# A change to a kernel

A Trainium2 kernel in raw Bass. Each change is traced through the code before it is run; then its result is given, and at the end why.

## The inputs

From the reference program:

~~~python
D_MODEL = 1024
BATCH = 1
SEQ = 1024
DEPTH = 1
D_MIX = D_MODEL
N_HEADS_A = 8
HEAD_DIM_A = 64
D_A = N_HEADS_A * HEAD_DIM_A
KV_RANK = 128
N_IDX_HEADS = 8
IDX_DIM = 32
TOPK_MAX = 256
Q_BLOCK = 128
N_POOL_GROUPS = 4
POOL_GROUP_DIM = 64
D_B = N_POOL_GROUPS * POOL_GROUP_DIM
POOL_WINDOWS = (2, 4, 8, 16)
D_C = D_MIX - D_A - D_B
CONV_WIDTH = 31
COL_Q = D_A
COL_KV = COL_Q + KV_RANK
COL_IQ = COL_KV + N_IDX_HEADS * IDX_DIM
COL_IK = COL_IQ + IDX_DIM
COL_IW = COL_IK + N_IDX_HEADS
COL_POOL = COL_IW + D_B
D_IN = COL_POOL + 2 * D_C
SPLIT_POINTS = (COL_Q, COL_KV, COL_IQ, COL_IK, COL_IW, COL_POOL)
N_EXPERTS = 16
N_EXPERT_GROUPS = 4
EXPERTS_PER_GROUP = N_EXPERTS // N_EXPERT_GROUPS
TOP_K = 2
D_EXPERT = 512
MOE_CHUNK = 2048
ALPHA = (2 * DEPTH) ** 0.25
BETA = (8 * DEPTH) ** -0.25
LN_EPS = 1e-5
kernel_name = "hymba_dsa_pool_conformer_groupmoe_deepnorm"
_drawn_inputs = setup_inputs
def setup_inputs(seed: int = 0) -> dict:
    key = jax.random.key(seed)
    ks = jax.random.split(key, 24)
    L = DEPTH
    nrm = lambda k, shape, s: jax.random.normal(k, shape, jnp.float32) * s
    return {
        "x": nrm(ks[0], (BATCH, SEQ, D_MODEL), 1.0),
        "w_in": nrm(ks[1], (L, D_MODEL, D_IN), D_MODEL ** -0.5),
        "kv_norm_g": 1.0 + nrm(ks[2], (L, KV_RANK), 0.02),
        "w_uk": nrm(ks[3], (L, N_HEADS_A, KV_RANK, HEAD_DIM_A), KV_RANK ** -0.5),
        "w_uv": nrm(ks[4], (L, N_HEADS_A, KV_RANK, HEAD_DIM_A), KV_RANK ** -0.5),
        "w_pool": nrm(ks[5], (L, N_POOL_GROUPS, POOL_GROUP_DIM, POOL_GROUP_DIM), POOL_GROUP_DIM ** -0.5),
        "pool_scale": 1.0 + nrm(ks[6], (L, D_B), 0.02),
        "conv_w": nrm(ks[7], (L, CONV_WIDTH, 1, D_C), CONV_WIDTH ** -0.5),
        "conv_b": nrm(ks[8], (L, D_C), 0.02),
        "conv_ln_g": 1.0 + nrm(ks[9], (L, D_C), 0.02),
        "conv_ln_b": nrm(ks[10], (L, D_C), 0.02),
        "w_o": nrm(ks[11], (L, D_MIX, D_MODEL), BETA * D_MIX ** -0.5),
        "ln1_g": 1.0 + nrm(ks[12], (L, D_MODEL), 0.02),
        "ln1_b": nrm(ks[13], (L, D_MODEL), 0.02),
        "router_w": nrm(ks[14], (D_MODEL, N_EXPERTS), D_MODEL ** -0.5),
        "router_bias": nrm(ks[15], (N_EXPERTS,), 0.01),
        "w_gate": nrm(ks[16], (L, N_EXPERTS, D_MODEL, D_EXPERT), D_MODEL ** -0.5),
        "w_up": nrm(ks[17], (L, N_EXPERTS, D_MODEL, D_EXPERT), D_MODEL ** -0.5),
        "w_down": nrm(ks[18], (L, N_EXPERTS, D_EXPERT, D_MODEL), BETA * D_EXPERT ** -0.5),
        "ln2_g": 1.0 + nrm(ks[19], (L, D_MODEL), 0.02),
        "ln2_b": nrm(ks[20], (L, D_MODEL), 0.02),
    }
def setup_inputs(seed=0):
    import zlib
    import numpy as np
    out = dict(_drawn_inputs(seed))
    spreads = {}
    factors = {'kv_norm_g': 8.0,
     'pool_scale': 12.993,
     'conv_b': 4.867,
     'conv_ln_g': 15.833,
     'conv_ln_b': 13.565,
     'ln2_g': 8.053,
     'ln2_b': 8.366}
    for name, (base, spread) in spreads.items():
        noise = np.random.default_rng([zlib.crc32(name.encode()), seed]).standard_normal(out[name].shape)
        drawn = base * np.exp(spread * noise) if base else spread * noise
        out[name] = __import__('jax').numpy.asarray(drawn.astype(out[name].dtype))
    for name, factor in factors.items():
        out[name] = (out[name] * factor).astype(out[name].dtype)
    return out
~~~

## The kernel

This version passes the check below. Parts that the changes do not touch are left out, as marked.

~~~python
from contextlib import ExitStack
import numpy as np
import concourse.bass as bass
from concourse import mybir
F32, F32R, I32, BF16 = mybir.dt.float32, mybir.dt.float32r, mybir.dt.int32, mybir.dt.bfloat16
ALU, ACT, AX = mybir.AluOpType, mybir.ActivationFunctionType, mybir.AxisListType
P = 128
S, D = 1024, 1024
NT, KT = S // P, D // P
HEADS, HD, RANK = 8, 64, 128
IHEADS, IDIM, TOPK = 8, 32, 256
FIRST_TOPK = TOPK // P
TAPS = 31
WINDOWS = (2, 4, 8, 16)
EXPERTS, GROUPS, PER_GROUP, DE = 16, 4, 4, 512
FT = DE // P
# ... lines 17 to 20 left out
TILES = 2 * S // P + EXPERTS - 1
# ... lines 22 to 71 left out
def attention_steps():
# ... lines 73 to 107 left out
    for p, (b, j) in enumerate(PAIRS):
# ... lines 109 to 133 left out
        if p == len(PAIRS) - 3:
            steps.append(("split", 0))
            for c in range(2):
                unit("cm", c, act=False, dve=True)
        if p == len(PAIRS) - 2:
            for c in range(2):
                steps.append(("csq", c))
            steps.append(("split", 1))
# ... lines 142 to 164 left out
def program(nc, a):
    ctx = ExitStack()
    with ctx:
# ... lines 168 to 212 left out
        xT_hi = at("xT_hi", [P, KT, S], F32R, R3)
        xT_lo = at("xT_lo", [P, KT, S], F32R, R3 + 32)
        w_raw = at("w_raw", [P, 2, KT, P], F32, R3 + 64)
        w_hi = at("w_hi", [P, 2, KT, P], F32R, R3 + 72)
        w_lo = at("w_lo", [P, 2, KT, P], F32R, R3 + 80)
# ... lines 218 to 220 left out
        mix = at("mix", [P, KT, S], F32, R3 + 32)
# ... lines 222 to 224 left out
        mix_hi = at("mix_hi", [P, KT, S], F32R, R1)
        mix_lo = at("mix_lo", [P, KT, S], F32R, 96)
        wo_hi = [at("wo_hi0", [P, KT, 512], F32R, 128), at("wo_hi1", [P, KT, 512], F32R, 148)]
        wo_lo = [at("wo_lo0", [P, KT, 512], F32R, 180), at("wo_lo1", [P, KT, 512], F32R, 164)]
# ... lines 229 to 235 left out
        raw = at("raw", [P, 6, 4 * DE], F32, SC)
        whi = at("whi", [P, 6, 4 * DE], F32R, 96)
        wlo = at("wlo", [P, 6, 4 * DE], F32R, 144)
        xg = at("xg", [P, D], F32, 192)
        xgT_hi = at("xgT_hi", [P, KT, P], F32R, 196)
        xgT_lo = at("xgT_lo", [P, KT, P], F32R, 200)
        silu = at("silu", [P, DE], F32, CST + 0.5)
        hid = at("hid", [P, DE], F32, CST + 2.5)
# ... lines 244 to 263 left out
        rw = sm[:, 290:418].rearrange("p (k e) -> p k e", k=KT)
# ... lines 265 to 276 left out
        tile_no = rt[:, 1308:1308 + TILES + 1]
        gate_of, row_no = rt[:, 1356:1372], rt[:, 1372:1373]
        spare_no, filled = rt[:, 1376:1376 + TILES + 1], rt[:, 1408:1408 + TILES + 1]
        ntile, cum, ones17 = (rt[:, 1440 + 17 * i:1457 + 17 * i] for i in range(3))
        thr8 = rt[:, 1492:1500]
        slot_row = at("slot_row", [P, 2 * NT, P], BF16, RT + 11)
        slot_col = at("slot_col", [P, 2 * NT, 2, TILES + 1], BF16, RT + 15)
        gate_col = at("gate_col", [P, 2 * NT, 3, TILES + 1], BF16, RT + 6)
        apart = at("apart", [P, 2 * NT, TILES + 1], BF16, RT + 9)
# ... lines 286 to 289 left out
        tile_b = at("tile_b", [P, TILES + 1], BF16, RT + 18)
# ... lines 291 to 295 left out
        ended_by = at("ended_by", [1, TILES + 1, EXPERTS], F32, CST + 1.5)[:]
        ones32 = rk[0:1, 0:TILES + 1]
        expert_row, live_row, fresh_row, loads_row = (rk[0:1, 96 + 32 * i:96 + 32 * i + TILES + 1] for i in range(4))
        tiles_used = rk[0:1, 60:61]
# ... lines 300 to 302 left out
        expert_of, fresh_of, loads_of = (tile_row[:, 32 * i:32 * i + TILES + 1] for i in range(3))
        last_tile, prev_tile = tile_row[:, 96:97], tile_row[:, 97:98]
        slot_token = at("slot_token", [P, TILES + 1], I32, END)
        slot_gate = at("slot_gate", [P, TILES + 1], F32, END + 0.125)
        idx_now = at("idx_now", [P, 1], I32, END + 0.25)
        idx_add = at("idx_add", [P, 1], I32, END + 0.3125)
        ps = ctx.enter_context(nc.psum_tensor("ps", [P, 8, 512], F32))
# ... lines 310 to 320 left out
        x1_d = nc.dram_tensor("x1_d", (P + S, D), F32, kind="Internal").ap()
        acc_d = nc.dram_tensor("acc_d", (P + S, D), F32, kind="Internal").ap()
# ... lines 323 to 346 left out
        ln_in, wo_hi_s, wo_lo_s, wo_mm = sem("ln_in"), sem("wo_hi_s"), sem("wo_lo_s"), sem("wo_mm")
        y1_set, stat, ln_sd, ln_scaled, x1_set = (sem(n) for n in ("y1_set", "stat", "ln_sd", "ln_scaled", "x1_set"))
        stat1, ln1_sd, ln1_gain = sem("stat1"), sem("ln1_sd"), sem("ln1_gain")
        x1_tr, x1T_set, x1_out = sem("x1_tr"), sem("x1T_set"), sem("x1_out")
        spare_rows, acc_out = sem("spare_rows"), sem("acc_out")
# ... lines 352 to 354 left out
        experts_set, places_set, rconst = sem("experts_set"), sem("places_set"), sem("rconst")
        hot_set, table_mm, table_set, idx0_set = (sem(n) for n in ("hot_set", "table_mm", "table_set", "idx0_set"))
        raw_in = [sem(f"raw_in{i}") for i in range(6)]
# ... lines 358 to 374 left out
        def x1_tile(t):
            return xa[:, t, :] if t < 4 else xb[:, t - 4, :]
# ... lines 377 to 391 left out
        def _(sp):
# ... lines 393 to 421 left out
            def stack(i):
                for part in range(4):
                    rows = slice(part * IDIM, (part + 1) * IDIM)
                    src = iqT_hi if part < 2 else iqT_lo
                    for h4 in range(4):
                        sp.dma_start(f32(stack_iq[rows, 4 * i + h4, :]), f32(src[h4 * IDIM:(h4 + 1) * IDIM, i, :])
# ... lines 428 to 439 left out
            for rows in (x1_d, acc_d):
                sp.dma_start(rows[0:P, :], a["x"][0, 0:P, :]).then_inc(spare_rows, 16)
            sp.wait_ge(masked_max, 2 * last_pair(5) + 2)
            for hf in range(2):
                for k in range(KT):
                    n = hf * KT + k
                    if n >= 4:
                        sp.wait_ge(wo_lo_s, n - 3)
                    kk = MIX_ORDER[k]
                    sp.dma_start(wo_raw[:, n % 4], a["w_o"][0, kk * P:(kk + 1) * P, hf * 512:(hf + 1) * 512]
                                 ).then_inc(wo_in[n % 4], 16)
            for hf in range(2):
                for t in range(NT):
                    n = hf * NT + t
                    if n >= 4:
# ... lines 455 to 489 stand in the diff
            if_fresh(TILES - 1, down)
            last_t = sp.value_load(last_tile, min_val=MIN_TILES - 1, max_val=TILES - 1)
            last_load = sp.value_load(loads_of[0:1, bass.ds(last_t, 1)], min_val=0, max_val=EXPERTS - 1)
            sp.wait_ge(gu_lo, last_load * 4 + 4)
            sp.dma_start(ln2_g[:], a["ln2_g"][0].partition_broadcast(P)).then_inc(ln2_in, 16)
            sp.dma_start(ln2_b[:], a["ln2_b"][0].partition_broadcast(P)).then_inc(ln2_in, 16)
            sp.wait_ge(y_out, last_t * 16 + 16)
            for t in range(NT):
                sp.dma_start(x1_tile(t), acc_d[(t + 1) * P:(t + 2) * P, :]).then_inc(acc_in[t], 16)
            for t in range(NT):
                sp.wait_ge(fin_done, t + 1)
                sp.dma_start(a["out"][0, t * P:(t + 1) * P, :], x1_tile(t)).then_inc(out_done, 16)
            sp.wait_ge(out_done, 16 * NT)
        @block.tensor
        def _(pe):
# ... lines 505 to 511 left out
            def unit(k, between):
# ... lines 513 to 518 left out
                if j is not None:
                    t0, n = COLS[j][2][i]
                    pe.wait_ge(w_lo_s, j + 1)
                    for kk in range(KT):
                        last = three(pe, out[:, 0:n], w_hi[:, j % 2, kk, :], w_lo[:, j % 2, kk, :],
                                     xT_hi[:, kk, t0:t0 + n], xT_lo[:, kk, t0:t0 + n], kk == 0, kk == KT - 1)
                        if scores and kk < KT - 1 and (kk + 1) * len(between) // KT > kk * len(between) // KT:
# ... lines 526 to 530 left out
                elif name == "mr":
                    pe.wait_ge(kv_rstd, 1)
                    for t in range(4):
                        last = pe.matmul(out[:, t * P:(t + 1) * P], rstd_kv[:, 4 * i + t:4 * i + t + 1].to_broadcast([P, P]),
                                         ident[:], start=True, stop=True)
                elif name == "key":
# ... lines 537 to 539 left out
                    half, j = divmod(i, 4)
                    last = pe.matmul(out, wuk[:, 2 * j:2 * j + 2, :].rearrange("p h d -> p (h d)"),
                                     cT[:, half * 512:(half + 1) * 512], start=True, stop=True)
# ... lines 543 to 567 left out
            for g in range(2 * NT):
                t, half = divmod(g, 2)
# ... lines 570 to 572 left out
                if half == 0:
# ... lines 574 to 576 left out
                for k in range(4):
                    kk = half * 4 + k
# ... lines 579 to 601 left out
            def projected(hf, t, i):
                k = MIX_ORDER[i]
                out = ps[:, t if hf == 0 else 4 + t % 4, :]
                return three(pe, out, mix_hi[:, k, t * P:(t + 1) * P], mix_lo[:, k, t * P:(t + 1) * P],
                             wo_hi[hf][:, k, :], wo_lo_at(hf, i), i == 0, i == KT - 1)
            for step in STEPS:
# ... lines 608 to 635 left out
                elif kind == "early":
# ... lines 637 to 639 left out
                    pe.wait_ge(wo_lo_s, i + 1)
# ... lines 641 to 695 left out
                elif kind == "cb":
                    _, c, r = step
                    pe.wait_ge(conv_n, 1)
                    for t in range(4):
                        last = pe.matmul(out[:, t * P:(t + 1) * P], crstd[:, 4 * c + t:4 * c + t + 1].to_broadcast([P, P]),
                                         ident[:], start=True, stop=True)
                    last.then_inc(ring_mm, 1)
            def x1_transposes(t):
                pe.wait_ge(x1_set, t + 1)
                for half in range(2):
                    if t:
                        pe.wait_ge(x1T_set, 2 * t + half - 1)
                    for k in range(4):
                        kk = half * 4 + k
                        last = pe.transpose(ps[:, half, k * P:(k + 1) * P], x1_tile(t)[:, kk * P:(kk + 1) * P], ident[:])
                    last.then_inc(x1_tr, 1)
            def logits(t):
                pe.wait_ge(x1T_set, 2 * t + 2)
                for k in range(KT):
                    last = pe.matmul(ps[:, 2, t * 16:(t + 1) * 16], x1T[k // 4][:, k % 4, t * P:(t + 1) * P], rw[:, k, :],
                                     start=k == 0, stop=k == KT - 1)
# ... lines 717 to 720 left out
            for i in range(KT):
                pe.wait_ge(wo_lo_s, i + 1)
                pe.wait_ge(mix_lo_s, i + 1)
                for t in range(4 if i < EARLY else 0, NT):
                    last = projected(0, t, i)
                    if i == KT - 1:
                        last.then_inc(wo_mm, 1)
            pe.wait_ge(route_in, 32)
            for t in range(NT):
                pe.wait_ge(y1_set, 4 + t % 4 + 1 if t < 4 else NT + t - 3)
                for i in range(KT):
                    if t == 0:
                        pe.wait_ge(wo_lo_s, KT + i + 1)
                    last = projected(1, t, i)
                last.then_inc(wo_mm, 1)
# ... lines 736 to 745 left out
            for t in range(NT):
                last = pe.matmul(ps[:, 6, 0:EXPERTS], ones_b[:], pick[:, t * 16:(t + 1) * 16], start=t == 0, stop=t == NT - 1)
# ... lines 748 to 753 left out
            for n in range(2 * NT):
                last = pe.matmul(ps[:, 4, 0:2 * (TILES + 1)], slot_row[:, n, :],
# ... lines 756 to 758 left out
            for n in range(2 * NT):
                last = pe.matmul(ps[:, 7, 0:3 * (TILES + 1)], slot_row[:, n, :],
                                 gate_col[:, n].rearrange("p c t -> p (c t)"), start=n == 0, stop=n == 2 * NT - 1)
            last.then_inc(gate_mm, 1)
            def xgT(t):
                pe.wait_ge(xg_in, t * 16 + 16)
                for k in range(KT):
                    last = pe.transpose(pair(2)[:, k * P:(k + 1) * P], xg[:, k::KT], ident[:])
                last.then_inc(xg_tr, 1)
            def loads(t):
                return pe.value_load(loads_of[0:1, bass.ds(t, 1)], min_val=0, max_val=EXPERTS - 1)
            def gate_up(t, loaded):
                pe.wait_ge(xgT_lo_s, t + 1)
                for n in range(4):
                    out = ps[:, n % 2, :]
                    pe.wait_ge(gu_lo, loaded * 4 + (n + 1))
                    for k in range(4):
                        kk = 4 * (n // 2) + k
                        last = three(pe, out, xgT_hi[:, kk, :], xgT_lo[:, kk, :], whi[:, n, k * DE:(k + 1) * DE],
                                     wlo[:, n, k * DE:(k + 1) * DE], kk == 0, kk == KT - 1)
                    last.then_inc(gu_used, 1)
            def down(t, loaded):
                pe.wait_ge(hT_lo_s, t + 1)
                if not (isinstance(t, int) and t == 0):
                    pe.wait_ge(y_set, t)
                for n in range(2):
                    pe.wait_ge(dn_lo, loaded * 2 + (n + 1))
                    for k in range(2):
                        for c in range(2):
                            col = k * D + c * 512
                            ft = 2 * n + k
                            last = three(pe, pair(1)[:, c * 512:(c + 1) * 512], hT_hi[:, ft, :], hT_lo[:, ft, :],
                                         whi[:, 4 + n, col:col + 512], wlo[:, 4 + n, col:col + 512],
                                         ft == 0, ft == FT - 1)
                    last.then_inc(dn_used, 1)
            def hidT(t):
                pe.wait_ge(hid_set, t + 1)
# ... lines 796 to 802 stand in the diff
            xgT(1)
            hidT(0)
            def tile(t):
                gate_up(t, loads(t))
                xgT(t + 1)
                down(t - 1, loads(t - 1))
                hidT(t)
            tile(1)
            with pe.Fori(2, TILES) as t:
                with pe.If(t <= last_t):
                    tile(t)
            down(last_t, loads(last_t))
        @block.scalar
        def _(act):
# ... lines 817 to 821 left out
            for g in range(2 * NT):
                t, half = divmod(g, 2)
# ... lines 824 to 826 left out
                act.copy(xT_hi[:, half * 4:half * 4 + 4, t * P:(t + 1) * P],
                         ps[:, g % 4, :].rearrange("p (k n) -> p k n", k=4)).then_inc(x_hi, 1)
            def unit(k):
# ... lines 830 to 832 left out
                src = unit_bank(k)
# ... lines 834 to 836 left out
                if name == "kv":
                    act.activation(sq[:, tok], src, ACT.Square).then_inc(kv_sq, 1)
                    act.copy(kvT[:, tok], src).then_inc(unit_act, 1)
                elif name == "ikw":
                    if i == 0:
                        act.wait_ge(x_tr, 2 * NT)
                    act.copy(iT[:, tok], src).then_inc(unit_act, 1)
# ... lines 844 to 846 left out
                elif name[:2] == "iq":
                    act.copy(iqT_hi[:, int(name[2]), t0 - 256:t0 - 256 + n], src[:, 0:n]).then_inc(unit_act, 1)
                elif name == "ms":
                    act.activation(rstd_kv[:], src[:, 0:NT], ACT.Sqrt, bias=eps).then_inc(unit_act, 1)
                elif name == "key":
                    half, j = divmod(i, 4)
                    act.activation(keyT[:, j, half * 512:(half + 1) * 512], src, ACT.Copy, scale=HD ** -0.5
                                   ).then_inc(unit_act, 1)
                elif name == "val":
                    act.copy(value[:, i, :], src).then_inc(unit_act, 1)
                elif name[:4] == "gate":
# ... lines 858 to 860 left out
                    act.activation(sig[:, int(name[4]), tok], src, ACT.Sigmoid).then_inc(unit_act, 1)
                elif name[:4] == "pool":
                    if name == "pool0" and i == 0:
                        act.wait_ge(unit_dve, seen(BY_DVE, UNITS.index(("mr", 1, None))))
                    act.copy(uT[:, int(name[4]), PAD_U + t0:PAD_U + t0 + n], src).then_inc(unit_act, 1)
                elif name[0] == "q":
                    act.copy(qT[:, int(name[1]), tok], src).then_inc(unit_act, 1)
# ... lines 868 to 883 left out
            def count(r):
                act.wait_ge(cand_set, r + 1)
                for i, b in enumerate(COUNT_ACT):
# ... lines 887 to 889 left out
                    act.activation(junk_act[:, 0:WIDTH[b]], bias[:, AT[b]:AT[b] + WIDTH[b]], ACT.Sign,
                                   bias=cands[r % 2][:, c:c + 1], scale=-1.0, accum_out=res[:, c:c + 1]
# ... lines 892 to 900 left out
            def mix_split(n):
                k = MIX_ORDER[n % KT]
                if n < KT:
# ... lines 904 to 911 left out
                if n == KT:
                    act.wait_ge(mix_lo_s, KT)
                act.wait_ge(wo_in[n % 4], 16 * (n // 4 + 1))
                act.copy(wo_hi[n // KT][:, k, :], wo_raw[:, n % 4]).then_inc(wo_hi_s, 1)
            for step in STEPS:
                kind = step[0]
                if kind in RING:
                    r = step[-1]
                    src = ps[:, 4 + (r + 2) % 3, :]
# ... lines 921 to 923 left out
                if kind == "rl_rep":
# ... lines 925 to 928 left out
                    act.copy(rlrep[RL_NO[b] % 2][:], rowsum[:, b * HEADS:(b + 1) * HEADS].unsqueeze(2).to_broadcast([P, HEADS, HD])
                             ).then_inc(rl_rep, 1)
                elif kind == "split":
# ... lines 932 to 939 left out
                elif kind == "exp":
# ... lines 941 to 945 left out
                    act.activation(row, row, ACT.Exp,
                                   bias=negmax[:, c:c + 1], scale=-1.0, accum_out=rowsum[:, c:c + 1]).then_inc(exped, 1)
                elif kind == "pt":
# ... lines 949 to 953 left out
                    act.copy(pT[:, no % PT_BUFS, 0:w], src[:, 0:w]).then_inc(ring_act, 1)
# ... lines 955 to 958 left out
                elif kind == "pw":
                    _, i, c, r = step
                    act.activation(mix[:, 4 + i, c * 512:(c + 1) * 512], src, ACT.Copy, scale=pscale[:, i:i + 1]
# ... lines 962 to 968 left out
                elif kind == "cv":
                    act.activation(crstd[:], src[:, 0:NT], ACT.Sqrt, bias=eps).then_inc(ring_act, 1)
# ... lines 971 to 974 left out
            for n in range(EARLY, 2 * KT):
# ... lines 976 to 978 left out
            def x1T_copy(t):
                for half in range(2):
                    act.wait_ge(x1_tr, 2 * t + half + 1)
                    act.copy(x1T[half][:, :, t * P:(t + 1) * P],
                             ps[:, half, :].rearrange("p (k n) -> p k n", k=4)).then_inc(x1T_set, 1)
# ... lines 984 to 998 left out
            act.wait_ge(wo_mm, 2 * NT)
            act.activation(aff, ps[:, 2, 0:128], ACT.Sigmoid).then_inc(aff_set, 1)
            def split(t, pieces, loaded):
                for n in pieces:
                    act.wait_ge(raw_in[n], loaded * 16 + 16)
                    if not (isinstance(t, int) and t == 0):
                        if n < 4:
                            act.wait_ge(gu_used, t * 4 + (n - 3))
                        else:
                            act.wait_ge(dn_used, t * 2 + (n - 5))
                    act.copy(whi[:, n, :], raw[:, n, :]).then_inc(gu_hi if n < 4 else dn_hi, 1)
            def split_new(t, pieces):
                fresh = act.value_load(fresh_of[0:1, bass.ds(t, 1)], min_val=0, max_val=1)
                with act.If(fresh == 1):
                    split(t, pieces, act.value_load(loads_of[0:1, bass.ds(t, 1)], min_val=0, max_val=EXPERTS - 1))
# ... lines 1014 to 1016 left out
                    act.wait_ge(gu_used, t * 4)
                act.copy(xgT_hi[:].rearrange("p k n -> p (k n)"), pair(2)).then_inc(xgT_hi_s, 1)
            def gated(t):
                act.wait_ge(gu_used, t * 4 + 4)
                if not (isinstance(t, int) and t == 0):
                    act.wait_ge(hid_set, t)
                act.activation(silu[:], ps[:, 0, :], ACT.Silu).then_inc(silu_set, 1)
            def h_hi_part(t):
                act.wait_ge(h_tr, t + 1)
                act.copy(hT_hi[:].rearrange("p f n -> p (f n)"), ps[:, 6, :]).then_inc(hT_hi_s, 1)
            def y_part(t):
                act.wait_ge(dn_used, t * 2 + 2)
# ... lines 1029 to 1037 stand in the diff
            x_hi_part(1)
            split_new(1, [3])
            h_hi_part(0)
            split(0, (4, 5), 0)
            def tile(t):
                split_new(t + 1, range(3))
                gated(t)
                x_hi_part(t + 1)
                split_new(t + 1, [3])
                y_part(t - 1)
                h_hi_part(t)
                split_new(t, (4, 5))
            tile(1)
            with act.Fori(2, TILES) as t:
# ... lines 1052 to 1057 left out
            for t in range(NT):
                norm(t, x1_tile(t), eps2)
        @block.vector
        def _(dve):
            own = [0]
            def link(ins):
                own[0] += 1
                ins.then_inc(dve_chain, 1)
                dve.wait_ge(dve_chain, own[0])
# ... lines 1067 to 1083 left out
            for g in range(2 * NT):
                t, half = divmod(g, 2)
                if g == NT:
                    w_split(0)
                part = (slice(None), slice(half * 4, half * 4 + 4), slice(t * P, (t + 1) * P))
# ... lines 1089 to 1092 left out
            def unit(k):
# ... lines 1094 to 1103 left out
                src = ps[:, 4 + k % 4, :]
                t0, n = COLS[j][2][i] if j is not None else (i * 512, 512)
                if name[:2] == "iq":
                    part = (slice(None), int(name[2]), slice(t0 - 256, t0 - 256 + n))
                    dve.wait_ge(unit_act, seen(BY_ACT, k))
                    dve.tensor_tensor(iqT_lo[part], src[:, 0:n], f32(iqT_hi[part]), ALU.subtract).then_inc(unit_dve, 1)
                elif name == "mr":
                    dve.wait_ge(unit_mm, k + 1)
                    dve.scalar_tensor_tensor(cT[:, t0:t0 + n], kvT[:, t0:t0 + n], kvg, src, ALU.mult, ALU.mult
                                             ).then_inc(unit_dve, 1)
                elif name == "iwT":
                    dve.wait_ge(unit_mm, k + 1)
                    dve.tensor_scalar(iw[:, 4 * i:4 * i + 4, :],
                                      src.rearrange("p (t c) -> p t c", t=4)[:, :, IDIM:IDIM + IHEADS],
                                      (IHEADS * IDIM) ** -0.5, None, ALU.mult).then_inc(unit_dve, 1)
                elif name[0] == "a":
# ... lines 1120 to 1124 left out
                    dve.tensor_tensor(hpad[:, ti, PAD_H + t0:PAD_H + t0 + n], src, sig[:, ti, t0:t0 + n], ALU.mult
                                      ).then_inc(unit_dve, 1)
            def index(u):
# ... lines 1128 to 1136 left out
                if h == IHEADS - 1:
                    c = COLUMN[b]
                    dve.wait_ge(idx_sum, u + 1)
                    dve.tensor_reduce(top_score[:, c:c + 1], acc, AX.X, ALU.max, apply_absolute_value=True
# ... lines 1141 to 1152 left out
            for b in BLOCKS:
                c = COLUMN[b]
                dve.memset(thr[:, c:c + 1], float(WIDTH[b] - (TOPK if b in COUNT_DVE else 2 * TOPK)))
# ... lines 1156 to 1161 left out
            for r in range(ROUNDS):
                step, now, then = 2.0 ** -r, cands[r % 2], cands[(r + 1) % 2]
                dve.tensor_scalar(floor, spot, -step / 2 if r + 1 < ROUNDS else -step, None, ALU.add)
                for i, b in enumerate(COUNT_DVE):
# ... lines 1166 to 1168 left out
                    dve.tensor_scalar(junk_dve[:, 0:WIDTH[b]], bias[:, AT[b]:AT[b] + WIDTH[b]], now[:, c:c + 1], 0.0,
                                      ALU.is_lt, ALU.add, accum_out=res[:, c:c + 1]).then_inc(counted_dve, 1)
                if rest:
                    item(*rest.pop(0))
                elif taps < TAPS_PE:
# ... lines 1174 to 1176 left out
                    dve.tensor_tensor(diag[:, taps:taps + n, :], unit_diag.unsqueeze(1).to_broadcast([P, n, P]),
                                      convw[:, taps:taps + n].unsqueeze(2).to_broadcast([P, n, P]), ALU.mult
# ... lines 1179 to 1192 left out
            def choose(b, k):
# ... lines 1194 to 1196 left out
                if k == 0:
                    link(dve.tensor_scalar(A, x, hi[:, c:c + 1], 0.0, ALU.is_gt, ALU.add, accum_out=need[:, c:c + 1]))
                elif k == 1:
                    link(dve.tensor_scalar(need[:, c:c + 1], need[:, c:c + 1], -1.0, float(TOPK), ALU.mult, ALU.add))
                elif k == 2:
                    link(dve.scalar_tensor_tensor(T, x, lo[:, c:c + 1], A, ALU.is_ge, ALU.subtract))
# ... lines 1203 to 1210 left out
            def wo_split(n):
                k = MIX_ORDER[n % KT]
                if n < KT:
# ... lines 1214 to 1217 left out
                dve.tensor_tensor(wo_lo_at(n // KT, n % KT), wo_raw[:, n % 4], f32(wo_hi[n // KT][:, k, :]), ALU.subtract
                                  ).then_inc(wo_lo_s, 1)
            for step in STEPS:
                kind = step[0]
                if kind in RING:
                    r = step[-1]
                    src = ps[:, 4 + (r + 2) % 3, :]
# ... lines 1225 to 1229 left out
                elif kind == "split":
                    wo_split(step[1])
                elif kind == "qk":
                    _, b, j = step
                    for h in (2 * j, 2 * j + 1):
# ... lines 1235 to 1250 left out
                        dve.tensor_tensor_reduce(out=probs_at(u)[:, 0:WIDTH[b]], in0=scores_at(u, WIDTH[b]),
                                                 in1=bias[:, AT[b]:AT[b] + WIDTH[b]], scale=-1.0, scalar=3.0e38,
                                                 op0=ALU.add, op1=ALU.min, accum_out=negmax[:, col:col + 1]
                                                 ).then_inc(masked_max, 1)
                elif kind == "pt":
# ... lines 1256 to 1259 left out
                    dve.tensor_copy(pT[:, no % PT_BUFS, 0:w], src[:, 0:w]).then_inc(ring_dve, 1)
# ... lines 1261 to 1265 left out
                elif kind == "rl":
# ... lines 1267 to 1269 left out
                    dve.tensor_tensor(part, part, src.rearrange("p (j n) -> p j n", j=4), ALU.mult).then_inc(ring_dve, 1)
                elif kind == "cm":
                    _, c, r = step
                    for i in range(2):
                        ch = conv[:, i, c * 512:(c + 1) * 512]
                        dve.tensor_tensor(ch, ch, src, ALU.subtract).then_inc(ring_dve if i else conv_c, 1)
# ... lines 1276 to 1278 left out
                elif kind == "cb":
                    _, c, r = step
                    dve.wait_ge(conv_sq, 4)
                    for i in range(2):
                        ch = conv[:, i, c * 512:(c + 1) * 512]
                        dve.tensor_tensor(ch, ch, src, ALU.mult).then_inc(ring_dve if i else conv_n, 1)
            def first_norm(t):
                x, mean, sd = x1_tile(t), mv1[:, t, 0:1], sd1[:, t:t + 1]
# ... lines 1287 to 1295 left out
                dve.scalar_tensor_tensor(x, x, sd, ln_b[:], ALU.mult, ALU.add).then_inc(x1_set, 1)
# ... lines 1297 to 1313 left out
            for n in range(EARLY, 2 * KT):
                wo_split(n)
            for n in range(2 * NT):
                hf, t = divmod(n, NT)
                y = x1_tile(t)[:, hf * 512:(hf + 1) * 512]
                dve.wait_ge(wo_mm, n + 1)
                dve.wait_ge(xr_in[n % 4], 16 * (n // 4 + 1))
                out = ps[:, t if hf == 0 else 4 + t % 4, :]
                dve.scalar_tensor_tensor(y, x_res[:, n % 4], ALPHA, out, ALU.mult, ALU.add).then_inc(y1_set, 1)
                if hf:
                    dve.wait_ge(y1_set, n + 1)
# ... lines 1325 to 1332 left out
            link(dve.tensor_tensor(score3, aff3, rbias.unsqueeze(1).to_broadcast([P, NT, EXPERTS]), ALU.add))
# ... lines 1334 to 1337 left out
            link(dve.tensor_reduce(gs, pairs, AX.X, ALU.max))
            gs3, gv3 = gs.rearrange("p (t g) -> p t g", t=NT), gv.rearrange("p (t g) -> p t g", t=NT)
            fg3 = first_g.rearrange("p (t g) -> p t g", t=NT)
            def first_best(values, weights, scratch, onehot, n):
                wide = [P, NT, n]
                link(dve.tensor_reduce(top, values, AX.X, ALU.max))
                link(dve.tensor_tensor(scratch, values, top.unsqueeze(2).to_broadcast(wide), ALU.is_equal))
                link(dve.tensor_tensor(scratch, scratch, weights.unsqueeze(1).to_broadcast(wide), ALU.mult))
                link(dve.tensor_reduce(top, scratch, AX.X, ALU.max))
                link(dve.tensor_tensor(onehot, scratch, top.unsqueeze(2).to_broadcast(wide), ALU.is_equal))
            first_best(gs3, w4, gv3, fg3, GROUPS)
            link(dve.tensor_scalar(first_g, first_g, BIG, -BIG, ALU.mult, ALU.add))
            link(dve.tensor_tensor(masked.rearrange("p (n c) -> p n c", c=PER_GROUP), s4,
                                   first_g.unsqueeze(2).to_broadcast([P, NT * GROUPS, PER_GROUP]), ALU.add))
            masked3, pick3 = masked.rearrange("p (t e) -> p t e", t=NT), onehot_tmp.rearrange("p (t e) -> p t e", t=NT)
            oh3 = [oh.rearrange("p (t e) -> p t e", t=NT) for oh in (oh1, oh2)]
            first_best(masked3, w16, pick3, oh3[0], EXPERTS)
            link(dve.scalar_tensor_tensor(masked, oh1, -BIG, masked, ALU.mult, ALU.add))
            first_best(masked3, w16, pick3, oh3[1], EXPERTS)
            for oh, g_ in ((oh3[0], ga), (oh3[1], gb)):
                link(dve.tensor_tensor(pick3, aff3, oh, ALU.mult))
                link(dve.tensor_reduce(g_, pick3, AX.X, ALU.add))
            dve.tensor_tensor(pick[:], oh1, oh2, ALU.add).then_inc(oh_set, 1)
            link(dve.tensor_tensor(gsum, ga, gb, ALU.add))
            link(dve.reciprocal(gsum, gsum))
            dve.scalar_tensor_tensor(gate_of[:, 0:NT], ga, 1.0 / ALPHA, gsum, ALU.mult, ALU.mult)
            link(dve.scalar_tensor_tensor(gate_of[:, NT:2 * NT], gb, 1.0 / ALPHA, gsum, ALU.mult, ALU.mult))
            dve.wait_ge(count_mm, 1)
# ... lines 1366 to 1371 stand in the diff
                                          ps[:, 7, 0:P].rearrange("p (t e) -> p t e", t=NT), ALU.mult, ALU.add))
            link(dve.tensor_tensor(oh12.rearrange("p (i n) -> p i n", i=2), oh12.rearrange("p (i n) -> p i n", i=2),
                                   masked.unsqueeze(1).to_broadcast([P, 2, P]), ALU.mult))
            link(dve.tensor_reduce(slotf, oh12.rearrange("p (n e) -> p n e", e=EXPERTS), AX.X, ALU.add))
            dve.tensor_scalar(slot_i, slotf, -1.0, None, ALU.add).then_inc(places_set, 1)
            dve.wait_ge(places_set, 1)
            dve.tensor_scalar(row_i, slot_i, P - 1, None, ALU.bitwise_and)
# ... lines 1379 to 1397 stand in the diff
            link(dve.tensor_tensor(apart[:], tile_b[:].unsqueeze(1).to_broadcast(wide),
                                   col_b[:].unsqueeze(2).to_broadcast(wide), ALU.subtract))
            dve.tensor_scalar(slot_col[:, :, 0, :], apart[:], 0.0, row_no, ALU.is_equal, ALU.mult)
            dve.scalar_tensor_tensor(slot_col[:, :, 1, :], apart[:], 0.0, base_b[:].unsqueeze(2).to_broadcast(wide),
                                     ALU.is_equal, ALU.mult).then_inc(hot_set, 1)
            for i in range(3):
                part = gate_b[:, i, :]
                link(dve.tensor_copy(part, gate_of))
                if i < 2:
                    link(dve.tensor_tensor(gate_of, gate_of, part, ALU.subtract))
            dve.wait_ge(table_mm, 1)
            n = TILES + 1
            link(dve.tensor_copy(spare_no, ps[:, 4, 0:n]))
# ... lines 1411 to 1416 stand in the diff
                                                gate_b[:, i, :].unsqueeze(2).to_broadcast(wide), ALU.is_equal, ALU.mult)
            last.then_inc(gate_hot, 1)
            def gate_table():
                dve.wait_ge(gate_mm, 1)
                dve.wait_ge(table_set, 1)
                link(dve.tensor_copy(filled, ps[:, 7, 0:n]))
                link(dve.tensor_tensor(filled, filled, ps[:, 7, n:2 * n], ALU.add))
                dve.tensor_tensor(slot_gate[:], filled, ps[:, 7, 2 * n:3 * n], ALU.add).then_inc(gates_set, 1)
                dve.wait_ge(gates_set, 1)
            def split(pieces, loaded):
                for n in pieces:
                    if n < 4:
                        dve.wait_ge(gu_hi, loaded * 4 + (n + 1))
                    else:
                        dve.wait_ge(dn_hi, loaded * 2 + (n - 3))
                    dve.tensor_tensor(wlo[:, n, :], raw[:, n, :], f32(whi[:, n, :]), ALU.subtract
                                      ).then_inc(gu_lo if n < 4 else dn_lo, 1)
            def split_new(t, pieces):
                fresh = dve.value_load(fresh_of[0:1, bass.ds(t, 1)], min_val=0, max_val=1)
                with dve.If(fresh == 1):
                    split(pieces, dve.value_load(loads_of[0:1, bass.ds(t, 1)], min_val=0, max_val=EXPERTS - 1))
            def x_lo_part(t):
                dve.wait_ge(xgT_hi_s, t + 1)
                dve.tensor_tensor(xgT_lo[:].rearrange("p k n -> p (k n)"), pair(2),
                                  f32(xgT_hi[:]).rearrange("p k n -> p (k n)"), ALU.subtract).then_inc(xgT_lo_s, 1)
            def hidden(t):
                dve.wait_ge(silu_set, t + 1)
                if not (isinstance(t, int) and t == 0):
                    dve.wait_ge(h_tr, t)
                dve.scalar_tensor_tensor(hid[:], silu[:], slot_gate[:, bass.ds(t, 1)], ps[:, 1, :], ALU.mult, ALU.mult
                                         ).then_inc(hid_set, 1)
            def h_lo_part(t):
                dve.wait_ge(hT_hi_s, t + 1)
                dve.tensor_tensor(hT_lo[:].rearrange("p f n -> p (f n)"), ps[:, 6, :],
                                  f32(hT_hi[:]).rearrange("p f n -> p (f n)"), ALU.subtract).then_inc(hT_lo_s, 1)
# ... lines 1452 to 1460 stand in the diff
            split_new(1, [3])
            h_lo_part(0)
            split((4, 5), 0)
            def tile(t):
                split_new(t + 1, range(3))
                hidden(t)
                x_lo_part(t + 1)
                split_new(t + 1, [3])
                h_lo_part(t)
                split_new(t, (4, 5))
            tile(1)
            with dve.Fori(2, TILES) as t:
# ... lines 1473 to 1475 left out
            for t in range(NT):
                dve.wait_ge(acc_in[t], 16)
                norm_stats(t, x1_tile(t), t and (t - 1, x1_tile(t - 1), pair(2)))
            norm_gain(NT - 1, x1_tile(NT - 1), pair(2))
        @block.gpsimd
        def _(pool):
# ... lines 1482 to 1489 left out
            for b in range(FIRST_TOPK):
                diag = bias[:, AT[b] + b * P:AT[b] + (b + 1) * P]
                pool.affine_select(diag, diag, [[-1, P]], ALU.is_ge, -BIG, 0, 1).then_inc(tri_set, 1)
            for i, b in enumerate(BLOCKS):
                diag = bias[:, AT[b] + b * P:AT[b] + (b + 1) * P]
                pool.wait_ge(bound, i + 1)
                pool.affine_select(diag, diag, [[-1, P]], ALU.is_ge, -3.0e38, 0, 1).then_inc(masked_s, 1)
# ... lines 1497 to 1501 left out
            def link(ins):
                own[0] += 1
                ins.then_inc(pool_chain, 1)
                pool.wait_ge(pool_chain, own[0])
            def tap(w):
                src, by = hpad[:, 1, w:w + S], convw[:, TAPS + w:TAPS + w + 1]
                if w == 0:
                    pool.tensor_scalar(conv[:, 1, :], src, by, convb[:, 1:2], ALU.mult, ALU.add).then_inc(conv1, 1)
                else:
                    pool.wait_ge(conv1, w)
                    pool.tensor_scalar(tapped[:], src, by, None, ALU.mult).then_inc(conv1_mul, 1)
# ... lines 1513 to 1545 left out
            pool.wait_ge(y1_set, 2 * NT)
            pool.iota(w4, [[-1, GROUPS]], GROUPS, 0, **small).then_inc(rconst, 1)
            pool.iota(w16, [[-1, EXPERTS]], EXPERTS, 0, **small)
            pool.iota(thr8, [[P, NT]], 0, 0, **small)
            pool.memset(ntile[:, 0:1], 0.0)
            pool.memset(ones17, 1.0)
            pool.memset(ones32, 1.0)
# ... lines 1553 to 1555 left out
            pool.iota(tile_no, [[1, TILES + 1]], 0, 0, **small)
            pool.iota(tile_b[:], [[1, TILES + 1]], 0, 0, **small)
# ... lines 1558 to 1560 left out
            pool.affine_select(tri_b[:], tri_b[:], [[1, P]], ALU.is_ge, 0.0, 0, -1).then_inc(rconst, 1)
            pool.wait_ge(table_set, 1)
            pool.tensor_copy(idx_now[:], slot_token[:, 0:1]).then_inc(idx0_set, 1)
            pool.wait_ge(x1_out, 16 * NT)
            pool.wait_ge(spare_rows, 32)
            pool.wait_ge(idx0_set, 1)
            pool.indirect_dma_start(xg[:], None, x1_d, bass.IndirectOffsetOnAxis(ap=idx_now[:], axis=0)
                                    ).then_inc(xg_in, 16)
            def fetch(t):
                pool.wait_ge(xg_tr, t)
                pool.tensor_copy(idx_now[:], slot_token[:, bass.ds(t, 1)]).then_inc(idx_set, 1)
                pool.wait_ge(x1_out, 16 * NT)
                pool.wait_ge(idx_set, t)
                pool.indirect_dma_start(xg[:], None, x1_d, bass.IndirectOffsetOnAxis(ap=idx_now[:], axis=0)
                                        ).then_inc(xg_in, 16)
            def add_rows(t):
                if isinstance(t, int) and t == 0:
                    pool.wait_ge(acc_out, 16 * NT)
                else:
                    pool.wait_ge(y_out, t * 16)
                pool.tensor_copy(idx_add[:], slot_token[:, bass.ds(t, 1)]).then_inc(idx_add_set, 1)
                pool.wait_ge(idx_add_set, t + 1)
                pool.wait_ge(y_set, t + 1)
# ... lines 1584 to 1589 stand in the diff
            add_rows(0)
            with pool.Fori(4, TILES + 1) as t:
                with pool.If(t <= last_t + 1):
                    fetch(t)
                    add_rows(t - 3)
            add_rows(pool.value_load(prev_tile, min_val=MIN_TILES - 2, max_val=TILES - 2))
            add_rows(last_t)
            pool.wait_ge(ln2_in, 32)
            def add_b(t):
                pool.wait_ge(ln_scaled, t + 1)
                pool.tensor_tensor(x1_tile(t), x1_tile(t), ln2_b[:], ALU.add).then_inc(fin_done, 1)
            for t in range(NT):
                add_b(t)
_INS = ["x", "w_in", "kv_norm_g", "w_uk", "w_uv", "w_pool", "pool_scale", "conv_w", "conv_b", "conv_ln_g",
        "conv_ln_b", "w_o", "ln1_g", "ln1_b", "router_w", "router_bias", "w_gate", "w_up", "w_down", "ln2_g", "ln2_b"]
# ... lines 1605 to 1616 left out
~~~

## The check

Each version is built for the chip and then run in the instruction-level simulator with its race detector on. The run must end, and the outputs must be finite and agree with the reference within bounds. A version can fail by a data race, a semaphore race, a deadlock, NaN or inf, wrong values, a read of memory that it has not written, or a refusal by the build. The simulator fills memory that was never written with NaN and refuses most reads of bytes that still belong to an earlier tile.

## Change 1, to the kernel above

~~~diff
--- before.py
+++ after.py
@@ -455,35 +455,37 @@
                         sp.wait_ge(y1_set, n - 3)
                     sp.dma_start(x_res[:, n % 4], a["x"][0, t * P:(t + 1) * P, hf * 512:(hf + 1) * 512]
                                  ).then_inc(xr_in[n % 4], 16)
-            for t in range(NT):
-                sp.wait_ge(x1_set, t + 1)
-                sp.dma_start(x1_d[(t + 1) * P:(t + 2) * P, :], x1_tile(t)).then_inc(x1_out, 16)
-                sp.dma_start(acc_d[(t + 1) * P:(t + 2) * P, :], x1_tile(t)).then_inc(acc_out, 16)
-            sp.wait_ge(experts_set, 1)
             def expert(t):
                 return sp.value_load(expert_of[0:1, bass.ds(t, 1)], min_val=0, max_val=EXPERTS - 1)
+            def weights(name, e):
+                return a[name][0].rearrange("e (p k) n -> e p (k n)", p=P)[bass.ds(e, 1)].rearrange("e p n -> (e p) n")
             def gate_up(e, loaded):
                 for n, (w, half) in enumerate((("w_gate", 0), ("w_up", 0), ("w_gate", 1), ("w_up", 1))):
                     if loaded is not None:
                         sp.wait_ge(gu_lo, loaded * 4 + (n + 1))
-                    src = a[w][0].rearrange("e (p k) n -> e p (k n)", p=P)[
-                        bass.ds(e, 1), :, half * 4 * DE:(half + 1) * 4 * DE]
-                    sp.dma_start(raw[:, n, :], src.rearrange("e p n -> (e p) n")).then_inc(raw_in[n], 16)
+                    sp.dma_start(raw[:, n, :], weights(w, e)[:, half * 4 * DE:(half + 1) * 4 * DE]).then_inc(raw_in[n], 16)
             def down(e, loaded):
                 for n in range(2):
                     if loaded is not None:
                         sp.wait_ge(dn_lo, loaded * 2 + (n + 1))
-                    src = a["w_down"][0].rearrange("e (p k) n -> e p (k n)", p=P)[
-                        bass.ds(e, 1), :, n * 4 * DE:(n + 1) * 4 * DE]
-                    sp.dma_start(raw[:, 4 + n, :], src.rearrange("e p n -> (e p) n")).then_inc(raw_in[4 + n], 16)
+                    sp.dma_start(raw[:, 4 + n, :], weights("w_down", e)[:, n * 4 * DE:(n + 1) * 4 * DE]
+                                 ).then_inc(raw_in[4 + n], 16)
+            for t in range(NT):
+                if t == NT - 1:
+                    sp.wait_ge(wo_lo_s, 2 * KT)
+                    sp.wait_ge(y1_set, 2 * NT)
+                    sp.wait_ge(wo_mm, 2 * NT)
+                    gate_up(0, None)
+                sp.wait_ge(x1_set, t + 1)
+                sp.dma_start(x1_d[(t + 1) * P:(t + 2) * P, :], x1_tile(t)).then_inc(x1_out, 16)
+                sp.dma_start(acc_d[(t + 1) * P:(t + 2) * P, :], x1_tile(t)).then_inc(acc_out, 16)
+            down(0, None)
+            sp.wait_ge(experts_set, 1)
             def if_fresh(t, load):
                 fresh = sp.value_load(fresh_of[0:1, bass.ds(t, 1)], min_val=0, max_val=1)
                 with sp.If(fresh == 1):
                     load(expert(t), sp.value_load(loads_of[0:1, bass.ds(t - 1, 1)], min_val=0, max_val=EXPERTS - 1))
-            e = expert(0)
-            gate_up(e, None)
             if_fresh(1, gate_up)
-            down(e, None)
             with sp.Fori(2, TILES) as t:
                 if_fresh(t, gate_up)
                 if_fresh(t - 1, down)
@@ -796,7 +798,7 @@
                 for f in range(FT):
                     last = pe.transpose(ps[:, 6, f * P:(f + 1) * P], hid[:, f::FT], ident[:])
                 last.then_inc(h_tr, 1)
-            pe.wait_ge(table_set, 1)
+            pe.wait_ge(experts_set, 1)
             last_t = pe.value_load(last_tile, min_val=MIN_TILES - 1, max_val=TILES - 1)
             xgT(0)
             gate_up(0, 0)
@@ -1029,9 +1031,9 @@
                 if not (isinstance(t, int) and t == 0):
                     act.wait_ge(y_out, t * 16)
                 act.copy(ysb[:], pair(1)).then_inc(y_set, 1)
+            split(0, range(4), 0)
             act.wait_ge(experts_set, 1)
             last_t = act.value_load(last_tile, min_val=MIN_TILES - 1, max_val=TILES - 1)
-            split(0, range(4), 0)
             x_hi_part(0)
             split_new(1, range(3))
             gated(0)
@@ -1366,6 +1368,7 @@
             link(dve.tensor_tensor(over, ps[:, 6, 0:EXPERTS].unsqueeze(2).to_broadcast([P, EXPERTS, NT]),
                                    thr8.unsqueeze(1).to_broadcast([P, EXPERTS, NT]), ALU.is_gt))
             link(dve.tensor_reduce(ntile[:, 1:], over, AX.X, ALU.add))
+            link(dve.tensor_scalar(ntile[:, 1:2], ntile[:, 1:2], 1.0, None, ALU.max))
             link(dve.tensor_tensor_scan(cum, ones17, ntile, 0.0, ALU.mult, ALU.add))
             dve.wait_ge(rank_mm, 1)
             link(dve.scalar_tensor_tensor(masked3, cum[:, 0:EXPERTS].unsqueeze(1).to_broadcast([P, NT, EXPERTS]), float(P),
@@ -1379,19 +1382,6 @@
             link(dve.tensor_scalar(col_i, slot_i, 7, None, ALU.logical_shift_right))
             dve.tensor_copy(row_b[:], row_i)
             link(dve.tensor_copy(col_b[:], col_i))
-            link(dve.tensor_tensor(ended_by, tile_no[0:1, :].unsqueeze(2).to_broadcast([1, TILES + 1, EXPERTS]),
-                                   cum[0:1, 1:].unsqueeze(1).to_broadcast([1, TILES + 1, EXPERTS]), ALU.is_ge))
-            link(dve.tensor_reduce(expert_row, ended_by, AX.X, ALU.add))
-            link(dve.tensor_scalar(live_row, expert_row, float(EXPERTS), 0.0, ALU.is_lt, ALU.add, accum_out=tiles_used))
-            link(dve.tensor_tensor(fresh_row[:, 1:], expert_row[:, 1:], expert_row[:, :TILES], ALU.is_gt))
-            link(dve.memset(fresh_row[:, 0:1], 1.0))
-            link(dve.tensor_tensor(fresh_row, fresh_row, live_row, ALU.mult))
-            link(dve.tensor_tensor_scan(loads_row, ones32, fresh_row, -1.0, ALU.mult, ALU.add))
-            dve.tensor_scalar(expert_of, expert_row, float(EXPERTS - 1), None, ALU.min)
-            dve.tensor_copy(fresh_of, fresh_row)
-            dve.tensor_copy(loads_of, loads_row)
-            dve.tensor_scalar(prev_tile, tiles_used, -2.0, None, ALU.add)
-            dve.tensor_scalar(last_tile, tiles_used, -1.0, None, ALU.add).then_inc(experts_set, 1)
             hot, wide = [P, 2 * NT, P], [P, 2 * NT, TILES + 1]
             dve.tensor_tensor(slot_row[:], place_b[:].unsqueeze(1).to_broadcast(hot), row_b[:].unsqueeze(2).to_broadcast(hot),
                               ALU.is_equal)
@@ -1411,6 +1401,19 @@
             link(dve.tensor_tensor(filled, spare_no, ps[:, 4, n:2 * n], ALU.add))
             link(dve.tensor_scalar(spare_no, filled, 0.0, row_no, ALU.is_equal, ALU.mult))
             dve.tensor_tensor(slot_token[:], spare_no, filled, ALU.add).then_inc(table_set, 1)
+            link(dve.tensor_tensor(ended_by, tile_no[0:1, :].unsqueeze(2).to_broadcast([1, TILES + 1, EXPERTS]),
+                                   cum[0:1, 1:].unsqueeze(1).to_broadcast([1, TILES + 1, EXPERTS]), ALU.is_ge))
+            link(dve.tensor_reduce(expert_row, ended_by, AX.X, ALU.add))
+            link(dve.tensor_scalar(live_row, expert_row, float(EXPERTS), 0.0, ALU.is_lt, ALU.add, accum_out=tiles_used))
+            link(dve.tensor_tensor(fresh_row[:, 1:], expert_row[:, 1:], expert_row[:, :TILES], ALU.is_gt))
+            link(dve.memset(fresh_row[:, 0:1], 1.0))
+            link(dve.tensor_tensor(fresh_row, fresh_row, live_row, ALU.mult))
+            link(dve.tensor_tensor_scan(loads_row, ones32, fresh_row, -1.0, ALU.mult, ALU.add))
+            dve.tensor_scalar(expert_of, expert_row, float(EXPERTS - 1), None, ALU.min)
+            dve.tensor_copy(fresh_of, fresh_row)
+            dve.tensor_copy(loads_of, loads_row)
+            dve.tensor_scalar(prev_tile, tiles_used, -2.0, None, ALU.add)
+            dve.tensor_scalar(last_tile, tiles_used, -1.0, None, ALU.add).then_inc(experts_set, 1)
             dve.wait_ge(hot_set, 1)
             for i in range(3):
                 last = dve.scalar_tensor_tensor(gate_col[:, :, i, :], apart[:], 0.0,
@@ -1452,9 +1455,9 @@
             last_t = dve.value_load(last_tile, min_val=MIN_TILES - 1, max_val=TILES - 1)
             split([0], 0)
             gate_table()
-            split([1, 2], 0)
+            split([1], 0)
             x_lo_part(0)
-            split([3], 0)
+            split([2, 3], 0)
             split_new(1, range(3))
             hidden(0)
             x_lo_part(1)
@@ -1584,6 +1587,7 @@
                 pool.sem_inc(add_ready, 1)
                 pool.indirect_dma_start(acc_d, bass.IndirectOffsetOnAxis(ap=idx_add[:], axis=0), ysb[:], None,
                                         compute_op=ALU.add).then_inc(y_out, 16)
+            pool.wait_ge(experts_set, 1)
             last_t = pool.value_load(last_tile, min_val=MIN_TILES - 1, max_val=TILES - 1)
             for t in range(1, 4):
                 fetch(t)
~~~

### Trace

1. The hunks, in order.
   - SP: `gate_up(0, None)` is issued at `t == NT - 1` behind waits on `wo_lo_s`, `y1_set` and `wo_mm`. `down(0, None)` follows the x1 stores. Both precede `experts_set`. The helper `weights` is new, and `expert(0)` is no longer read.
   - PE: the wait before `last_tile` changes from `table_set` to `experts_set`.
   - ACT: `split(0, range(4), 0)` moves ahead of `experts_set`.
   - DVE: `ntile[:, 1:2]` gets a max with 1. The expert-row block moves behind `table_set`. The first splits regroup as [0], [1], [2, 3].
   - Pool: a wait on `experts_set` is added before `last_tile`.

2. Is tile 0 always expert 0's? `ntile[:, 0:1]` is 0 and `ntile[:, 1:]` holds the sixteen counts, so column 1 is expert 0. After the max, `cum[1] >= 1`. At tile 0 no `cum[1:]` entry is <= 0, so `expert_row[0] = 0`. `fresh_row[0]` is 1 times live 1, and the scan from -1.0 gives `loads_row[0] = 0`. The hardcoded expert 0 with load index 0 agrees. The new op takes an fp32 column and an immediate on VectorE, and it is itself linked, so the scan sees its result.

3. Can the forced tile overflow `TILES` = 16 + 15 = 31? With expert 0 empty, the other fifteen experts need at most floor((2048 + 15·127)/128) = 30 tiles. The forced tile makes 31. With expert 0 used, the bound is floor((2048 + 16·127)/128) = 31. Both fit, and the total never goes down, so a lower bound on tiles still holds.

4. What does an empty tile 0 compute? `filled` is 0 in each of its slots, so `spare_no` becomes `row_no` and the tokens name spare rows 0 to 127. Those rows of `x1_d` and `acc_d` are filled from `x`, and Pool waits `spare_rows` at 32. The gates are zero, so the add changes no output row. The start offsets come from the same raised `cum`, so the later tiles agree with it.

5. `weights` gives [16, 128, 4096] for each name: 1024 × 512 as (p k) n with k = 8 for gate and up, and 512 × 1024 with k = 4 for down. Selecting one expert leaves [128, 4096], and the half slices are 2048 columns, equal to `4 * DE`. The bytes are the same as in the old form. With `e = 0`, `bass.ds(0, 1)` is a constant slice.

6. Does the early weight load overwrite live data? `raw` is [P, 6, 2048] F32, 8 KiB per piece. Pieces 0 to 3 go out after `wo_lo_s` 16 (every `wo_raw` read by `wo_split` done), `y1_set` 16 (every `x_res` read done) and `wo_mm` 16 (every projection read of `mix_hi`, `mix_lo` and the `wo` pieces done). Pieces 4 and 5 follow the wait on `x1_set` 8, which covers the norm's read of `ln_b`. Other late users of that stage are `x1T`, the x1 tiles and `ln_g`, whose addresses and that of `SC` lie in lines left out. No printed line puts `x1T` or a routing table inside `raw`.

7. Can those SP waits form a cycle? `wo_mm` 16 needs the eight hf = 1 projections. They need `y1_set`, which needs `xr_in` and `wo_in`, and SP issued those loads in earlier loops. DVE makes `y1_set` 16 without any x1 store. The waits are therefore met, and tile 7's store merely follows.

8. ACT's early split writes `whi[:, 0:4]`, 96 to 128 KiB, the bytes of `mix_lo`. ACT has already waited `wo_mm` 16 before the sigmoid, so every projection reading `mix_lo` has completed. The wait `raw_in[n] >= 16` covers the whole DMA; the Trainium skill's DMA page says only the full 16 means the data landed. If `x1T` shares those bytes, the sigmoid already consumed logits made from it earlier on ACT's queue. `rt` temporaries stayed live past the old `whi` writes (`gate_of`, `row_no`), so that tensor is not there.

9. The moved DVE block reads `tile_no` (columns 1308 to 1339) and `cum` (1457 to 1473). The `rt` columns end at 1500·4 = 6000 bytes, below `gate_col` at RT + 6 KiB, and `slot_row` and `slot_col` sit at RT + 11 to 17. Between its old and new place DVE writes `slot_row`, `apart`, `slot_col`, `gate_b`, `gate_of`, `spare_no` (1376 to 1407), `filled` (1408 to 1439) and `slot_token`. None touches `cum` or `tile_no`. `ended_by` at CST + 1.5 overlaps `silu` and `hid` on partition 0. ACT's `gated(0)` is still behind `experts_set`, and `hidden(0)` comes later on DVE with a wait on `silu_set`. The base of `rk` is left out; no printed new write names its bytes.

10. Does PE lose protection without `table_set`? `xgT(0)` writes banks 4 and 5, and DVE reads bank 4 for the token table. Those reads are linked: DVE waits for their completion before the block that raises `experts_set`. So `experts_set` 1 implies bank 4 is free. The `last_tile` write carries that increment itself, so the value load follows it. The gate matmul into bank 7 sits before this wait on PE, and its `gate_hot` comes from DVE after `experts_set`, which is not held by PE's later wait.

11. Pool formerly got `last_tile` through `table_set`, which now precedes its write. The added wait restores that order. SP and ACT keep `experts_set` before their loads of `last_tile`, `fresh_of` and `loads_of`. DVE writes those itself; the line just before its `last_tile` load is left out.

12. Counts on the reordered start: ACT makes `gu_hi` 1 to 4 with no routing input. DVE takes 1, runs `gate_table`, takes 2, then `x_lo_part(0)` waits `xgT_hi_s` 1. ACT reaches `x_hi_part(0)` after `experts_set` with `xg_tr` 1 from PE, and PE's `xgT(0)` needs only `xg_in` 16. DVE then takes 3 and 4, and PE's `gate_up(0, 0)` takes `gu_lo` 1 to 4. A fresh tile 1 makes SP wait `gu_lo` 1 to 4 with loaded 0, all reached. Middle trips and the last are unchanged, and `split` keeps its order of n, so `gu_lo` 3 still means piece 2.

13. Every printed order closes. The riskiest new access is the early DMA into `raw`. It is closed for the visible tenants by `sp.wait_ge(wo_mm, 2 * NT)`, the two waits beside it and the `x1_set` wait. What stays open is only an alias in left-out addresses, which would show as a data race. The forecast is a pass.

Verdict before the run: it passes the check (chance of passing: 79 in 100).

### Result

The version read memory that it had not written, or went out of bounds.

~~~text
RuntimeError: Attempt to read data for sbuf tensor tile_row_145 (id: 102) accessed memory that's potentially conflicting with
  - junk_act_126 (line 170, 
~~~

## Trying a fix

The message names a read of `tile_row` on bytes still held by `junk_act` (line 170 belongs to `junk_act`; the text is cut, so the reader is unnamed). `last_tile` is `tile_row[:, 96:97]`. Line numbering puts DVE's load of it at line 1452, directly after `h_lo_part`'s body, so no wait is left out there, contrary to step 11. The change moved the write behind `table_set`. After it come only `wait_ge(hot_set, 1)`, already met, and the three unlinked `gate_col` operations. The value load runs on the sequencer and can read before the queued write lands. Formerly later linked operations made DVE wait past the write. The repair must supply a wait on completion: `experts_set` at the load. SP, PE, ACT and Pool already wait on it before `last_tile`; DVE's `fresh_of` and `loads_of` loads come later and are covered too.

~~~diff
--- before.py
+++ after.py
@@ -1453,4 +1453,5 @@
                 dve.tensor_tensor(hT_lo[:].rearrange("p f n -> p (f n)"), ps[:, 6, :],
                                   f32(hT_hi[:]).rearrange("p f n -> p (f n)"), ALU.subtract).then_inc(hT_lo_s, 1)
+            dve.wait_ge(experts_set, 1)
             last_t = dve.value_load(last_tile, min_val=MIN_TILES - 1, max_val=TILES - 1)
             split([0], 0)
~~~

The increment of `experts_set` sits on the `last_tile` write, queued before the new wait, so the load sees finished bytes and no cycle arises: the write needs only DVE's own chain and earlier table work. No count or space changes. The remaining risk is a second fault behind this one, chiefly the early load into `raw` meeting `x1T` or routing storage at an address not printed. The single wait makes a pass likely. Chance of passing: 82 in 100.

The patched version passed the check.

The run confirms that one wait closes the failure and that no further fault shows in this check; the patched version was not run on a chip. The patch cures the fault: `experts_set` rises when the write of `last_tile` completes. Every part of the change stays, and the `gate_col` writes can still be queued before the wait. The same wait directly after that write would also do, but would hold those writes back.

## Why change 1 failed

The deciding rule comes from the Trainium skill's VectorE page: program order does not make a same-engine read-after-write safe. In the passing kernel the link on `apart`, the wait on `table_mm` and the links on `spare_no` and `filled` stood between the write and the load, and a chain wait on a later Vector instruction covered the write. On a chip. A chip could read a stale tile count, so that the Vector engine skips tiles or enters too many (not run).

The trace in hindsight. Step 11 went wrong. It closed the Vector engine with "DVE writes those itself; the line just before its `last_tile` load is left out." Program order on one queue was taken as completion, without a check. The sentence's second half is false: every Vector line from the moved block to the load was printed, and outside function bodies not yet called none waits on `experts_set` or on a later link.

Listing what had stood between write and load before the move, and what remains after it, would have shown the protection gone. Step 9 looked at the move only for overwritten bytes. Step 11 was right to credit Pool's new wait, and the same question was due for the engine that writes.

Step 13 fell with it: "Every printed order closes" is false, and what stayed open was this printed load, not only an alias in left-out addresses. The tile arithmetic of step 3 (30 plus 1, and 31) and the column sums of step 9 recount correctly.

To carry over. When a block of writes moves later on a queue, list the completion waits that used to fall between its last write and each register load of the result, including loads on the writing engine itself.
